# A change to a kernel

A Trainium2 kernel in raw Bass. Each change is traced through the code before it is run; then its result is given, and at the end why.

## The inputs

From the reference program:

~~~python
D_MODEL = 1024
BATCH = 1
SEQ = 1024
DEPTH = 1
ATT_HEADS = 16
ATT_HEAD_DIM = 64
KV_LATENT = 128
IDX_HEADS = 8
IDX_DIM = 64
TOPK_MAX = 256
Q_BLOCK = 128
REL_BUCKETS = 32
REL_MAX_DIST = 128
SSM_INNER = 2 * D_MODEL
SSM_HEAD_DIM = 64
SSM_HEADS = SSM_INNER // SSM_HEAD_DIM
SSM_GROUPS = 4
SSM_HEADS_PER_GROUP = SSM_HEADS // SSM_GROUPS
SSM_STATE = 128
SSM_CONV = 4
SSM_CHUNK = 128
SSM_XBC = SSM_INNER + 2 * SSM_GROUPS * SSM_STATE
FFN_DIM = 2816
FFN_CONV = 3
EPS = 1e-6
IN_SPLITS = (
    ATT_HEADS * ATT_HEAD_DIM,
    KV_LATENT,
    IDX_HEADS * IDX_DIM,
    IDX_DIM,
    IDX_HEADS,
    SSM_INNER,
    SSM_XBC,
    SSM_HEADS,
    D_MODEL,
    D_MODEL,
)
IN_COLS = sum(IN_SPLITS)
MEM_TOKENS = 256
ROPE_THETA = 10000.0
RMS_EPS = 1e-6
NEG_INF = -1e30
MLA_HEADS = 8
Q_LORA = 256
KV_LORA = 128
MLA_NOPE = 64
MLA_ROPE = 32
MLA_QK = MLA_NOPE + MLA_ROPE
MLA_V = 64
MLA_W = MLA_HEADS * MLA_V
DIFF_HEADS = 4
DIFF_D = 32
DIFF_V = 2 * DIFF_D
MEM_HEADS = 4
def setup_inputs(seed=0):
    out = dict(first_inputs(seed))
    for name, value in second_inputs(seed + 1).items():
        if name != "x":
            out[name + "_2"] = value
    return out
def setup_inputs(seed=0):
    import zlib
    import numpy as np
    out = dict(_drawn_inputs(seed))
    spreads = {}
    factors = {'kv_norm': 5.002,
     'conv_ssm_b': 6.474,
     'conv_ffn_b': 7.479,
     'norm_g_2': 8.0,
     'mla_q_norm_g_2': 8.0,
     'mla_kv_norm_g_2': 8.0,
     'mla_qn_g_2': 8.0,
     'mla_kn_g_2': 8.0,
     'diff_qn_g_2': 8.0,
     'diff_kn_g_2': 8.0,
     'diff_lambda_2': 3.97,
     'diff_subln_g_2': 8.0,
     'mem_norm_g_2': 8.0,
     'mem_qn_g_2': 8.0,
     'mem_kn_g_2': 8.0}
    for name, (base, spread) in spreads.items():
        noise = np.random.default_rng([zlib.crc32(name.encode()), seed]).standard_normal(out[name].shape)
        drawn = base * np.exp(spread * noise) if base else spread * noise
        out[name] = __import__('jax').numpy.asarray(drawn.astype(out[name].dtype))
    for name, factor in factors.items():
        out[name] = (out[name] * factor).astype(out[name].dtype)
    return out
~~~

## The kernel

This version passes the check below. Parts that the changes do not touch are left out, as marked.

~~~python
import math
from contextlib import ExitStack
import numpy as np
import concourse.bass as bass
from concourse import mybir
F32 = mybir.dt.float32
BF16 = mybir.dt.bfloat16
I32 = mybir.dt.int32
F32R = mybir.dt.float32r
ALU = mybir.AluOpType
ACT = mybir.ActivationFunctionType
AX = mybir.AxisListType
P = 128
S = 1024
D = 1024
TT = S // P
KT = D // P
EPS = 1e-6
HEADS, HD = 16, 64
LAT = 128
IDXH = 8
TOPK = 256
INNER = 2048
SSMH = 32
GROUPS = 4
HPG = SSMH // GROUPS
CONV = 4
FFN = 2816
FT = FFN // P
XT = (INNER + 2 * GROUPS * 128) // P
O_Q, O_C, O_QI, O_KI, O_WI, O_Z, O_X, O_DT, O_GA, O_GS = (
    0, 1024, 1152, 1664, 1728, 1736, 3784, 6856, 6888, 7912)
BUCKETS, REL_MAX = 32, 128
MEMT = 256
MLAH, NOPE, ROPE, MQK = 8, 64, 32, 96
DH, DD = 8, 32
MEMH = 4
LAM0 = 0.8 - 0.6 * math.exp(-0.3 * 0)
THETA = 10000.0
BIG = 1e30
LOW, TAKEN, SPLIT = -3e38, -3.4e38, -3.2e38
Kf = 1024
W_SLOTS = 8
EXTRA_SLOTS = (12, 13, 14, 15)
def bucket_table():
    n = np.maximum(255 - np.arange(384), 0)
    exact = BUCKETS // 2
    large = exact + (np.log(np.maximum(n, 1).astype(np.float32) / exact)
                     / math.log(REL_MAX / exact) * (BUCKETS - exact)).astype(np.int32)
    b = np.where(n < exact, n, np.minimum(large, BUCKETS - 1))
    out = (b[None, :] == np.arange(BUCKETS)[:, None]).astype(np.float32)
    out[BUCKETS - 1] -= 1.0
    return out
def hybrid_two_blocks(nc, t):
    ctx = ExitStack()
    with ctx:
        def sb(name, shape, dt=F32):
            return ctx.enter_context(nc.sbuf_tensor(name, shape, dt))
        def sem(name):
            return ctx.enter_context(nc.semaphore(name))
        arena_at = -(-nc.sbuf_base // 32) * 32
        arena = sb("arena", [P, 49 * Kf])
        rounded_tiles = {}
        def rounded(off):
            if off not in rounded_tiles:
                rounded_tiles[off] = nc.alloc_sbuf_tensor_at(f"rounded{off}", [P, Kf], F32R,
                                                             offset=arena_at + int(off * Kf) * 4)
            return rounded_tiles[off][:, :]
        def at(off, *shape):
            o, n = int(off * Kf), int(np.prod(shape))
            v = arena[:, o:o + n]
            if len(shape) == 2:
                v = v.rearrange("p (a b) -> p a b", b=shape[1])
            if len(shape) == 3:
                v = v.rearrange("p (a b c) -> p a b c", b=shape[1], c=shape[2])
            return v
        ident = sb("ident", [P, P])
        scan = sb("scan", [P, 4, P])
        tri = scan[:, 0, :]
        after = scan[:, 1, :]
        ones = scan[:, 2, :]
        strip = sb("strip", [P, S], BF16)
        future = scan[:, 3, :]
        decay_out = future.rearrange("p (a b) -> p a b", a=2)
        cols = sb("cols", [P, 4, P])
        rows = sb("rows", [P, 544])
        dtbuf = sb("dtbuf", [P, TT, 2, SSMH])
        dt, adt = dtbuf[:, :, 0, :], dtbuf[:, :, 1, :]
# ... lines 89 to 92 left out
        negmax = sb("negmax", [P, 4])
        rsum = sb("rsum", [P, 8])
        rinv = sb("rinv", [P, 8])
        lam = sb("lam", [P, 8])
        negmax4, rsum4, rinv4 = [[stat[:, 98 + 12 * m + 4 * n:102 + 12 * m + 4 * n] for n in range(3)] for m in range(3)]
        head_gain = sb("head_gain", [P, 2])
        r_dtb, r_alog, r_dskip = rows[:, 0:32], rows[:, 32:64], rows[:, 64:96]
        r_qn, r_kn = rows[:, 96:192], rows[:, 192:288]
        r_dqn, r_dkn = rows[:, 288:320], rows[:, 320:352]
        sub_gain, head_pair = rows[:, 352:353], rows[:, 354:356]
        r_mqn, r_mkn = rows[:, 416:480], rows[:, 480:544]
        ROWS = [("dt_bias", r_dtb), ("a_log", r_alog), ("d_skip", r_dskip),
                ("mla_qn_g_2", r_qn), ("mla_kn_g_2", r_kn), ("diff_qn_g_2", r_dqn),
                ("diff_kn_g_2", r_dkn), ("mem_qn_g_2", r_mqn),
                ("mem_kn_g_2", r_mkn)]
        COLS = [("conv_ssm_w", 0, 0, CONV * XT), ("conv_ssm_b", 0, 96, XT), ("norm_mix", 0, 120, KT),
# ... lines 109 to 111 left out
        COL_ROWS = [128, 88, 88, 44]
        N_CONSTS = len(COLS) + 4
        def dram(name, shape):
            return nc.dram_tensor(name, shape, F32, kind="Internal").ap()
# ... lines 116 to 122 left out
        psum = ctx.enter_context(nc.psum_tensor("psum", [P, 8, 512], F32))
# ... lines 124 to 128 left out
        tile_of, before = {}, {}
        ALL, FOR_SCORES, FOR_TURNED, FOR_SUMS = (0, 8), (0, 4), (4, 7), (7, 8)
        def bank(name, n=1, ring=ALL):
            lo, hi = ring
            b = turn.get(ring, lo)
            b = b if b + n <= hi else lo
            turn[ring] = b + n if b + n < hi else lo
            before[name] = owner[b:b + n]
            used[b] += 1
            owner[b:b + n] = [(b, used[b])] * n
            tile_of[name] = (b, used[b], n)
            return psum_of(name)
        def psum_of(name):
            b, _, n = tile_of[name]
            return psum[:, b, :] if n == 1 else psum[:, b:b + n, :].rearrange("p a b -> p (a b)")
        def full(name):
            return filled[tile_of[name][0]]
        def completed(name):
            return filled[tile_of[name][0]], tile_of[name][1]
        def empty(name):
            return evacuated[tile_of[name][0]]
        def written(name):
            return evacuated[tile_of[name][0]], tile_of[name][1] + 1
        def vacated(name, k=0):
            b, count = before[name][k]
            return evacuated[b], count + 1
# ... lines 155 to 161 left out
        def slot_at(i):
            return 41 + i if i < W_SLOTS else EXTRA_SLOTS[i - W_SLOTS]
        def weight(name, pieces, gate=0, split=False, extra=None):
            n = 2 if split else 1
            i = next_slot[0]
# ... lines 167 to 178 left out
        def loaded(name):
            i, count = weights[name]
            return wslot_in[i], count
        def weight_at(name, n):
            base = at(slot_at(weights[name][0]), Kf)
            return base[:, 0:(Kf // n) * n].rearrange("p (a b) -> p a b", b=n)
        def split(name):
            return weights_split, split_order.index(name) + 1
        def parts_at(name, n):
            i = weights[name][0]
            return [rounded(slot_at(s))[:, 0:(Kf // n) * n].rearrange("p (a b) -> p a b", b=n) for s in (i + 1, i)]
        def kp(ap):
            return ap.rearrange("(k p) n -> p k n", p=P)
        w_in = kp(t["w_in"][0])
        w_in2 = kp(t["w_in_2"][0])
        def w_cols(name, w, k0, kn, lo, n, gate=0, split=False):
            weight(name, [(kn, n, 0, n, w[:, k0:k0 + kn, lo:lo + n])], gate, split)
        def w_wide(name, w, kn, lo, n, gate=0, split=False):
            for k in range(0, kn, 2):
                w_cols((name, k), w, k, 2, lo, n, gate, split)
# ... lines 199 to 201 left out
        C_N = LAT + IDXH + SSMH
# ... lines 203 to 238 left out
        for c, (lo, n) in enumerate(IN2):
# ... lines 240 to 263 left out
        hT_out = sem("hT_out")
        attT_out = sem("attT_out")
        bias_out = sem("bias_out")
        bias_in = sem("bias_in")
        dt_steps = sem("dt_steps")
        z_in = sem("z_in")
        step_made = sem("step_made")
        decay_made = sem("decay_made")
        state_decayed = sem("state_decayed")
        gated = sem("gated")
        ynorm = sem("ynorm")
        back_in = [sem(f"back_in{i}") for i in range(6)]
        x_again = sem("x_again")
# ... lines 277 to 330 left out
        PT_STEP = 384
# ... lines 332 to 335 left out
        def pT1_columns(u, b):
            d = b - 4 * (u["i"] // 4)
            start = (2048 + d * PT_STEP if u["i"] >= 4 else d * PT_STEP) if d >= 0 else b * 512
            return pT1[u["i"] // 4] + start / Kf
# ... lines 340 to 342 left out
        def xbc_at(j):
            return xsT[:, j, :] if j < 16 else bT[:, j - 16, :] if j < 20 else cT[:, j - 20, :]
        xdt = [at(0 + 2 * n, INNER) for n in range(2)]
        yb = [at(4 + 2 * n, INNER) for n in range(2)]
        state = at(8, INNER)
        zc = at(10, INNER)
        mix = [at(14 + n, S) for n in range(2)]
        step = [at(40 + n, S) for n in range(2)]
        xds = [at(42 + 0.5 * n, 512) for n in range(2)]
        btok = [at(43 + 0.5 * n, 512) for n in range(2)]
        cbm = [at(44 + 0.5 * n, 512) for n in range(2)]
        junk = at(45.5, 512)
        yhi, ylo = [[rounded(off + k) for k in range(2 * KT)] for off in (0, 16)]
        attTd = at(0, KT, S)
        ahi, alo = [[rounded(off + k) for k in range(KT)] for off in (16, 0)]
        mergedT = at(32, KT, S)
        mhi, mlo = [[rounded(off + k) for k in range(KT)] for off in (24, 32)]
        gate = at(40, S)
# ... lines 361 to 391 left out
        squared_n = {}
        def chain(name, col, width, by_act=False):
            stat_n[name] = len(stat_n) + 1
            stat_at[name] = (col, width)
# ... lines 396 to 427 left out
        def high(name):
            return high_made, part_order.index(name) + 1
        def parts(name):
            return parts_made, part_order.index(name) + 1
        def down_step(c, k):
            return c * (FT - 1) + k + 1
        def stat_of(name, k=None):
            col, width = stat_at[name]
            return stat[:, col:col + width] if k is None else stat[:, col + k:col + k + 1]
        def rooted(name):
            return rstd_ready, stat_n[name]
        def bc(ap, n, axis=2):
            shape = list(ap.shape)
            return ap.unsqueeze(axis).broadcast_to(shape[:axis] + [n] + shape[axis:])
        block = ctx.enter_context(nc.Block())
        def chunks(n):
            return [(lo, min(n, lo + 512)) for lo in range(0, n, 512)]
        def unit(ph, i, nk, q, k, v, **more):
            return dict(ph=ph, i=i, nk=nk, q=q, k=k, v=v, **more)
# ... lines 447 to 479 left out
        def first_map(u):
            return u["ph"] == "d" and u["m"] % 2 == 0
        def sweep_of(u):
            return "PV", u["ph"], u["h"], u["i"] // 4
# ... lines 484 to 486 left out
        T_LAG, PV_LAG = 5, 7
# ... lines 488 to 497 left out
        def probs_slot(n):
            return n % 6 if n < N_MLA else 6 + (n - N_MLA) % 8
        def held_by(s):
            return s - 6 if 6 <= s < N_MLA else s - 8 if s >= N_MLA + 8 else None
        def sweep_before(n):
            done = [m for m in sweeps2 if m < n and subs2[m]["i"] // 4 == subs2[n]["i"] // 4]
            return sweep_of(subs2[done[-1]]) if done else None
# ... lines 505 to 509 left out
        def last_group(u):
            return (u["nk"] - 1) // 4
        def end_phase(eng):
            eng.drain()
            eng.sem_inc(phase_done, 1)
        @block.tensor
        def _(pe):
            def mm(out, lhsT, rhs, start=True, stop=True):
                return pe.matmul(out, lhsT, rhs, start=start, stop=stop)
            def tr(out, src):
                n = src.shape[0]
                return pe.transpose(out, src, ident[0:n, 0:n])
            def four(name, blocks, ring=ALL):
                out = bank(name, 1, ring)
                pe.wait_ge(*vacated(name))
                for n, src in enumerate(blocks):
                    last = tr(out[:, n * P:(n + 1) * P], src)
                last.then_inc(full(name), 1)
# ... lines 528 to 553 left out
            def three(out, whigh, wlow, xhigh, xlow, first, last):
                mm(out, whigh, xlow, first, False)
                mm(out, whigh, xhigh, False, False)
                return mm(out, wlow, xhigh, False, last)
# ... lines 558 to 609 left out
            def norm_tiles(key, src, n0, tiles, before=None):
                for tt in tiles:
                    pe.wait_ge(scaled, n0 + tt + 1)
                    for half in range(2):
                        four((key, tt, half), [src[:, tt % 2, (4 * half + n) * P:(4 * half + n + 1) * P] for n in range(4)])
# ... lines 615 to 663 left out
            def keys_twice(h, half):
                name = ("kk", h, half)
                out = bank(name, 1, FOR_SCORES)
                pe.wait_ge(*vacated(name))
                pe.wait_ge(uk_doubled, h + 1)
                mm(out, uk_twice[h % 2], ckvT[:, half * 512:half * 512 + 512]).then_inc(full(name), 1)
            for half in range(2):
                keys_twice(0, half)
            for tt in range(TT):
                for half in range(2):
                    out = bank(("v", tt, half))
                    pe.wait_ge(*vacated(("v", tt, half)))
                    mm(out, ckvT[:, tt * P:(tt + 1) * P], uvT[:, half * 512:half * 512 + 512]).then_inc(full(("v", tt, half)), 1)
            for s in range(STEPS1):
                if s < N1:
# ... lines 679 to 684 left out
                    for lo, hi in chunks(u["nk"] * P):
                        k_high, k_low = u["k"](lo, hi)
                        mm(out[:, lo:hi], u["q"], k_high, True, False)
                        last = mm(out[:, lo:hi], u["q"], k_low, False, True)
                    last.then_inc(full(name), 1)
                if s in keys_at1:
                    keys_twice(*keys_at1[s])
# ... lines 692 to 699 left out
                if s in summing_at1:
# ... lines 701 to 714 left out
                    if s in summed_at1:
                        last.then_inc(full(name), 1)
            end_phase(pe)
            for j in range(XT):
# ... lines 719 to 721 left out
            def ssd_front(c):
                here = slice(c * P, (c + 1) * P)
                for g in range(GROUPS):
                    four(("xt", c, g), [xsT[:, 4 * g + n, here] for n in range(4)])
                four(("bt", c), [bT[:, n, here] for n in range(GROUPS)])
                out = bank(("cb", c))
                pe.wait_ge(*vacated(("cb", c)))
                for g in range(GROUPS):
                    last = mm(out[:, g * P:(g + 1) * P], bT[:, g, here], cT[:, g, here])
                last.then_inc(full(("cb", c)), 1)
                out = bank(("ea", c))
                pe.wait_ge(*vacated(("ea", c)))
                mm(out[:, 0:SSMH], tri[:, :], adt[:, c, :])
                mm(out[:, SSMH:2 * SSMH], ones[:, :], adt[:, c, :]).then_inc(full(("ea", c)), 1)
            def ssd_carry(c, g):
                here = slice(c * P, (c + 1) * P)
                pe.wait_ge(*written(("st", c - 1, g)))
                out = bank(("yo", c, g))
                pe.wait_ge(*vacated(("yo", c, g)))
                mm(out, cT[:, g, here], state[:, g * 512:(g + 1) * 512]).then_inc(full(("yo", c, g)), 1)
            def ssd_tail(n):
                c, g = n // GROUPS, n % GROUPS
                pe.wait_ge(*written(("sg", c, g)))
                out = bank(("yd", c, g))
                pe.wait_ge(*vacated(("yd", c, g)))
                for h in range(HPG):
                    lo = (HPG * g + h) * 64
                    last = mm(out[:, h * 64:h * 64 + 64], mix[n % 2][:, h * P:(h + 1) * P], xdt[c % 2][:, lo:lo + 64])
                last.then_inc(full(("yd", c, g)), 1)
                if c < TT - 1:
                    pe.wait_ge(*written(("bt", c)))
                    out = bank(("st", c, g))
                    pe.wait_ge(*vacated(("st", c, g)))
                    mm(out, btok[c % 2][:, g * P:(g + 1) * P], xds[n % 2]).then_inc(full(("st", c, g)), 1)
            NG = TT * GROUPS
            for n in range(NG + 4):
                c, g = n // GROUPS, n % GROUPS
                if n < NG:
                    if g == 0:
                        ssd_front(c)
                    if c:
                        ssd_carry(c, g)
                    pe.wait_ge(step_made, n + 1)
                    out = bank(("sg", c, g), 2)
                    pe.wait_ge(*vacated(("sg", c, g)))
                    pe.wait_ge(*vacated(("sg", c, g), 1))
                    for lo, hi in chunks(S):
                        last = mm(out[:, lo:hi], after, step[n % 2][:, lo:hi])
                    last.then_inc(full(("sg", c, g)), 1)
                if 1 <= n <= NG:
                    ssd_tail(n - 1)
                if n >= 4 and (n - 4) % GROUPS == 3:
                    cc = (n - 4) // GROUPS
                    pe.wait_ge(ynorm, cc + 1)
# ... lines 776 to 796 left out
            def memory():
# ... lines 798 to 804 left out
                for tt in range(2):
                    out = bank(("mem", tt))
                    pe.wait_ge(*vacated(("mem", tt)))
                    for k in range(KT):
                        last = mm(out, memT[:, k, tt * P:(tt + 1) * P], ws[k // 2][:, k % 2, :], k == 0, k == KT - 1)
                    last.then_inc(full(("mem", tt)), 1)
                for k in range(0, 8, 2):
                    spent_by[("mem", k)] = completed(("mem", 1))
            for c in range(2):
# ... lines 814 to 816 left out
                for k in range(FT):
# ... lines 818 to 822 left out
                    for tt in range(TT):
# ... lines 824 to 826 left out
                        if k == FT - 1:
                            last.then_inc(full(("dn", c, tt)), 1)
                    if k == FT - 1:
                        spent_by[(("dn", c), k - 1)] = completed(("dn", c, TT - 1))
# ... lines 831 to 939 left out
            def row_ap(name):
                a = t[name][0] if len(t[name].shape) > 1 else t[name]
                return a.rearrange("(k p) -> k p", p=P) if len(a.shape) == 1 else a.rearrange("j (k p) -> (j k) p", p=P)
# ... lines 943 to 955 left out
            def relative_bias():
                sp.wait_ge(*written("bias"))
                src = bias_row[0:HEADS, :].unsqueeze(1).broadcast_to([HEADS, P, 384])
                sp.dma_start(bias_d, src).then_inc(bias_out, 16)
                sp.wait_ge(bias_out, 16)
                src = bass.AP(bias_d.tensor, P - 1, [[384 - 1, P], [P * 384, HEADS], [1, 256]])
                sp.dma_start(biasT, src).then_inc(bias_in, 16)
            def gate_rows():
                sp.wait_ge(phase_done, 4 * 3)
                for c in range(TT):
                    if c:
                        sp.wait_ge(gated, GROUPS * c)
                    sp.dma_start(zc, z_d[c * P:(c + 1) * P, :]).then_inc(z_in, 16)
            def branch_inputs():
                sp.wait_ge(*completed(("so", 0, KT - 1)))
                sp.dma_start(attTd.rearrange("p k s -> p (k s)"), attT_d).then_inc(back_in[1], 16)
            def tokens_again():
                sp.wait_ge(phase_done, 4 * 1)
                sp.dma_start(hT.rearrange("p k s -> p (k s)"), hT_d).then_inc(back_in[0], 16)
            def residual():
                sp.wait_ge(*completed(("ao", KT - 1)))
                sp.dma_start(x1E, t["x"][0].rearrange("(a p) n -> p a n", p=P)).then_inc(x_again, 16)
            def mla_weights():
                sp.wait_ge(phase_done, 4 * 8)
                sp.dma_start(wuq, kp(t["w_uq_2"][0])).then_inc(w_small_in, 16)
                sp.dma_start(wukv, t["w_ukv_2"][0]).then_inc(w_small_in, 16)
# ... lines 982 to 999 left out
        def _(pool):
            def power(*names):
                for name in names:
                    pool.wait_ge(mean_ready, stat_n[name])
                    v = stat_of(name)
                    pool.tensor_tensor(out=v, in0=v, in1=neghalf[:, 0:1].broadcast_to(list(v.shape)),
                                       op=ALU.pow).then_inc(rstd_ready, 1)
            def split_weights(*names):
                for name in names:
                    n = 416 if name[0] == ("in2", 0) else P
                    raw = weight_at(name, n)
                    high_part, low_part = parts_at(name, n)
                    pool.wait_ge(*loaded(name))
                    pool.tensor_copy(high_part, raw)
                    pool.drain()
                    pool.tensor_tensor(out=low_part, in0=raw, in1=high_part.bitcast(F32),
                                       op=ALU.subtract).then_inc(weights_split, 1)
            for m, value in ((head_gain, 1.0), (ident, 0.0), (tri, 1.0), (after, 1.0), (ones, 1.0), (strip, 0.0), (future, 0.0),
                             (neghalf, -0.5)):
                pool.memset(m if m is future else m[:, :], value)
            pool.drain()
            pool.affine_select(out=ident[:, :], in_=ident[:, :], compare_op=ALU.not_equal, fill=1.0, base=0,
                               pattern=[[-1, P]], channel_multiplier=1)
            pool.affine_select(out=tri[:, :], in_=tri[:, :], compare_op=ALU.is_ge, fill=0.0, base=0,
                               pattern=[[1, P]], channel_multiplier=-1)
            pool.affine_select(out=after[:, :], in_=after[:, :], compare_op=ALU.is_gt, fill=0.0, base=0,
                               pattern=[[-1, P]], channel_multiplier=1)
            pool.affine_select(out=strip[:, S - P:S], in_=strip[:, S - P:S], compare_op=ALU.is_ge, fill=BIG, base=0,
                               pattern=[[-1, P]], channel_multiplier=1)
            pool.affine_select(out=future, in_=future, compare_op=ALU.is_ge, fill=LOW, base=0,
                               pattern=[[-1, P]], channel_multiplier=1)
            pool.drain()
            pool.sem_inc(consts_made, 1)
            power(*[("x", i) for i in range(TT)], "ckv")
            split_weights(*[("q", j) for j in range(8)])
            split_weights(*[(("z", c), k) for c in range(4) for k in range(0, 8, 2)])
            split_weights(*[("gate", g, j) for g in range(2) for j in range(KT)])
            end_phase(pool)
# ... lines 1038 to 1044 left out
                    split_weights(("x", h // 4 - 1))
            end_phase(pool)
            split_weights(*[("x", j) for j in range(3, XT)])
            end_phase(pool)
            pool.wait_ge(phase_done, 4 * 3)
            NG = TT * GROUPS
            for n in range(NG + 5):
                c, g = n // GROUPS, n % GROUPS
                if n < NG:
                    if n >= 2:
                        pool.wait_ge(*completed(("sg", (n - 2) // GROUPS, (n - 2) % GROUPS)))
                    pool.tensor_tensor(out=step[n % 2].rearrange("p (h l) -> p h l", l=P), in0=bc(tri[:, :], HPG, 1),
                                       in1=bc(adt[:, c, HPG * g:HPG * (g + 1)], P), op=ALU.mult).then_inc(step_made, 1)
                m = n - 2
                if GROUPS <= m < NG - GROUPS:
                    c, g = m // GROUPS, m % GROUPS
                    h = state[:, g * 512:(g + 1) * 512].rearrange("p (h c) -> p h c", h=HPG)
                    pool.wait_ge(*completed(("yo", c, g)))
                    pool.wait_ge(*written(("ea", c)))
# ... lines 1064 to 1120 left out
        def _(act):
            def copy(out, name, src=None, func=ACT.Copy, scale=1.0):
                act.wait_ge(*completed(name))
                src = psum_of(name) if src is None else src
                act.activation(out, src, func, scale=scale).then_inc(empty(name), 1)
            def high_part(out, src):
                return act.activation(out, src, ACT.Copy).then_inc(high_made, 1)
            def square_sum(name, src, junk, k=None):
                act.drain()
                ins = act.activation(junk, src, ACT.Square, accum_out=stat_of(name, k))
                return ins
            def scale_tile(name, key, src, buf, tt, first=False):
                if not first and tt >= 2:
                    act.wait_ge(*completed((key, tt - 2, 1)))
                act.wait_ge(*rooted(name))
                r = stat_of(name)
                act.activation(buf[:, tt % 2, :], src, ACT.Copy, scale=r).then_inc(scaled, 1)
            junkA = at(18, D)
            for n in range(TT + 2):
# ... lines 1140 to 1207 left out
            def key_highs(h, half):
                act.wait_ge(*completed(("kk", h, half)))
                act.activation(kshi[h % 2][:, half * 512:half * 512 + 512], psum_of(("kk", h, half)),
                               ACT.Copy).then_inc(key_high[half], 1)
            def query_highs(h):
                r, j = 64 * (h % 2), h // 2
                act.activation(qstack[h % 2][r:r + 64, :], qT[r:r + 64, j, :], ACT.Copy).then_inc(query_high, 1)
            for half in range(2):
                key_highs(0, half)
# ... lines 1217 to 1258 left out
            for j in range(XT):
                act.wait_ge(*written(("xc", j)))
                act.activation(xbc_at(j), xbc_at(j), ACT.Silu)
            end_phase(act)
            act.wait_ge(phase_done, 4 * 3)
            NG = TT * GROUPS
            for n in range(NG + 4):
                c, g = n // GROUPS, n % GROUPS
                if n < NG:
                    if g == 0:
                        copy(btok[c % 2], ("bt", c))
                        if c >= 3:
                            act.wait_ge(*written(("yo", c - 2, GROUPS - 1)))
                        if c >= 2:
                            act.wait_ge(*written(("st", c - 2, GROUPS - 1)))
                        copy(decay_out[:, c % 2, :], ("ea", c), psum_of(("ea", c))[:, 0:2 * SSMH], ACT.Exp)
                    act.wait_ge(*completed(("sg", c, g)))
                    segments = psum_of(("sg", c, g))
                    act.activation(segments, segments, ACT.Exp).then_inc(decay_made, 1)
                m = n - 2
                if 0 <= m < NG:
# ... lines 1280 to 1282 left out
                    if gg == GROUPS - 1:
                        ins.then_inc(squared, 1)
                if n >= 6 and (n - 6) % GROUPS == 0:
                    cc = (n - 6) // GROUPS
                    act.wait_ge(*rooted(("ssd", cc)))
                    for gg in range(GROUPS):
                        y = yb[cc % 2][:, gg * 512:(gg + 1) * 512]
                        ins = act.activation(y, y, ACT.Copy, scale=stat_of(("ssd", cc), gg))
                    ins.then_inc(ynorm, 1)
                if n >= 7 and (n - 7) % GROUPS == 0:
                    cc = (n - 7) // GROUPS
                    for q in range(4):
                        act.wait_ge(*completed(("yt", cc, q)))
                        src = psum_of(("yt", cc, q))
                        for m in range(4):
                            ins = act.activation(yT[:, 4 * q + m, cc * P:(cc + 1) * P], src[:, m * P:(m + 1) * P], ACT.Copy,
                                                 scale=cols[:, 1, 4 * q + m:4 * q + m + 1])
                        ins.then_inc(empty(("yt", cc, q)), 1)
            end_phase(act)
            act.wait_ge(phase_done, 4 * 4)
            def gate_again(n):
                act.dma_start(gate, gate_d[n // KT, n % KT]).then_inc(gate_in, 16)
# ... lines 1305 to 1476 left out
                        act.sem_inc(empty(("S", g)), 1)
# ... lines 1478 to 1492 left out
        def _(dve):
            def tt_(out, a, b, op):
                return dve.tensor_tensor(out=out, in0=a, in1=b, op=op)
            def stt(out, a, scalar, b, op0, op1):
                return dve.scalar_tensor_tensor(out=out, in0=a, scalar=scalar, in1=b, op0=op0, op1=op1)
            def mean(name, n):
                v = stat_of(name)
                dve.tensor_scalar(v, v, 1.0 / n, EPS, ALU.mult, ALU.add).then_inc(mean_ready, 1)
            def heads(ap, n):
                return ap.rearrange("p (h c) -> p h c", h=n)
            def with_gain(key, dst, m, col, tiles):
                for tt in tiles:
                    for half in range(2):
                        dve.wait_ge(*completed((key, tt, half)))
                        src = psum_of((key, tt, half)).rearrange("p (a b) -> p a b", b=P)
                        g = cols[:, m, col + 4 * half:col + 4 * half + 4]
                        tt_(dst[:, 4 * half:4 * half + 4, tt * P:(tt + 1) * P], src, bc(g, P), ALU.mult).then_inc(empty((key, tt, half)), 1)
            def low_part(name, out, src, high_part):
                dve.wait_ge(*high(name))
                return tt_(out, src, high_part.bitcast(F32), ALU.subtract).then_inc(parts_made, 1)
# ... lines 1513 to 1596 left out
            def key_lows(h, half):
                here = slice(half * 512, half * 512 + 512)
                dve.wait_ge(key_high[half], h + 1)
                tt_(kslo[h % 2][:, here], psum_of(("kk", h, half)), kshi[h % 2][:, here].bitcast(F32),
                    ALU.subtract).then_inc(empty(("kk", h, half)), 1)
            def query_lows(h):
                r, j = 64 * (h % 2), h // 2
                other = 64 - r
                q_high = qstack[h % 2][r:r + 64, :].bitcast(F32)
                dve.wait_ge(query_high, h + 1)
                tt_(qstack[h % 2][other:other + 64, :], qT[r:r + 64, j, :], q_high, ALU.subtract).then_inc(stack_ready, 1)
# ... lines 1608 to 1610 left out
            for tt in range(TT):
                for half in range(2):
                    dve.wait_ge(*completed(("v", tt, half)))
                    dve.tensor_copy(v[:, 4 * half:4 * half + 4, tt * P:(tt + 1) * P],
                                    psum_of(("v", tt, half)).rearrange("p (a b) -> p a b", b=P)).then_inc(empty(("v", tt, half)), 1)
            dve.wait_ge(bias_in, 16)
            for s in range(STEPS1):
# ... lines 1618 to 1625 left out
                if s < N1:
# ... lines 1627 to 1636 left out
                    dve.tensor_tensor_reduce(
                        out=probs1[s % len(probs1)][:, 0:w], in0=out[:, 0:w], in1=u["mask"], scale=1.0, scalar=3e38,
                        op0=ALU.add, op1=ALU.min, accum_out=negmax[:, s % 4:s % 4 + 1]).then_inc(empty(name), 1)
                if s - 2 in keys_at1:
                    key_lows(*keys_at1[s - 2])
# ... lines 1642 to 1648 left out
            for j in range(XT):
# ... lines 1650 to 1653 left out
                for m in (2, 1, 0):
                    dve.drain()
                    ins = stt(a[:, 3 - m:S], u[:, 0:S - 3 + m], cols[:, 0, m * XT + j:m * XT + j + 1], a[:, 3 - m:S],
                              ALU.mult, ALU.add)
                ins.then_inc(empty(("xc", j)), 1)
            end_phase(dve)
            dve.wait_ge(phase_done, 4 * 3)
            NG = TT * GROUPS
            tri4 = bc(tri[:, :], GROUPS, 1)
            def ssd_front(c):
                for g in range(GROUPS):
                    dve.wait_ge(*completed(("xt", c, g)))
                    src = heads(psum_of(("xt", c, g)), HPG)
                    span = slice(g * 512, (g + 1) * 512)
                    hs_ = slice(HPG * g, HPG * (g + 1))
                    if g == 0 and c >= 2:
                        dve.wait_ge(*completed(("yt", c - 2, 3)))
                    tt_(heads(yb[c % 2][:, span], HPG), src, bc(r_dskip[:, hs_], 64), ALU.mult)
                    tt_(heads(xdt[c % 2][:, span], HPG), src, bc(dt[:, c, hs_], 64), ALU.mult).then_inc(empty(("xt", c, g)), 1)
                dve.wait_ge(*completed(("cb", c)))
                tt_(heads(cbm[c % 2], GROUPS), heads(psum_of(("cb", c)), GROUPS), tri4, ALU.mult).then_inc(empty(("cb", c)), 1)
                dve.drain()
            def ssd_carry(c, g):
                dve.wait_ge(*written(("ea", c)))
                dve.wait_ge(*completed(("yo", c, g)))
                y = heads(psum_of(("yo", c, g)), HPG)
                tt_(y, y, bc(decay_out[:, c % 2, HPG * g:HPG * (g + 1)], 64), ALU.mult)
                dve.drain()
                y = yb[c % 2][:, g * 512:(g + 1) * 512]
                tt_(y, y, psum_of(("yo", c, g)), ALU.add).then_inc(empty(("yo", c, g)), 1)
            def ssd_mix(n):
                c, g = n // GROUPS, n % GROUPS
                dve.wait_ge(decay_made, n + 1)
                e, m = heads(psum_of(("sg", c, g)), HPG), heads(mix[n % 2], HPG)
                tail = e[:, :, P - 1:P].broadcast_to([P, HPG, 64])
                if c < TT - 1:
                    if n >= 2:
                        dve.wait_ge(*completed(("st", (n - 2) // GROUPS, (n - 2) % GROUPS)))
                    tt_(heads(xds[n % 2], HPG), heads(xdt[c % 2][:, g * 512:(g + 1) * 512], HPG), tail, ALU.mult)
                    dve.drain()
                tt_(m, e, bc(cbm[c % 2][:, g * P:(g + 1) * P], HPG, 1), ALU.mult).then_inc(empty(("sg", c, g)), 1)
            def ssd_tail(n):
                c, g = n // GROUPS, n % GROUPS
                span = slice(g * 512, (g + 1) * 512)
                y = yb[c % 2][:, span]
                dve.wait_ge(*completed(("yd", c, g)))
                tt_(y, y, psum_of(("yd", c, g)), ALU.add).then_inc(empty(("yd", c, g)), 1)
                h = state[:, span]
                if c < TT - 1:
                    dve.wait_ge(*completed(("st", c, g)))
                    if c:
                        dve.wait_ge(state_decayed, n - GROUPS + 1)
                    src = psum_of(("st", c, g))
                    (tt_(h, h, src, ALU.add) if c else dve.tensor_copy(h, src)).then_inc(empty(("st", c, g)), 1)
                dve.drain()
            for n in range(NG + 3):
                c, g = n // GROUPS, n % GROUPS
                if n >= 6 and (n - 6) % GROUPS == 0:
                    cc = (n - 6) // GROUPS
                    dve.wait_ge(squared, squared_n[("ssd", cc)])
                    mean(("ssd", cc), INNER // GROUPS)
                if n < NG:
                    if g == 0:
                        ssd_front(c)
                    if c:
                        ssd_carry(c, g)
                    ssd_mix(n)
                if 1 <= n <= NG:
                    ssd_tail(n - 1)
            end_phase(dve)
            dve.wait_ge(phase_done, 4 * 4)
            for k in range(2 * KT):
                low_part(("y", k), ylo[k], yT[:, k, :], yhi[k])
            for j in range(KT):
                m = mergedT[:, j, :]
                dve.wait_ge(*written(("so", 0, j)))
                dve.wait_ge(*completed(("so", 1, j)))
                tt_(m, m, psum_of(("so", 1, j)), ALU.add).then_inc(empty(("so", 1, j)), 1)
                dve.drain()
                dve.wait_ge(gate_in, 16 * (j + 1))
# ... lines 1734 to 1737 left out
            for j in range(KT + 1):
                if j < KT:
                    m = mergedT[:, j, :]
                    dve.wait_ge(gate_in, 16 * (KT + j + 1))
                    dve.wait_ge(*completed(("ao", j)))
                    tt_(gate, gate, psum_of(("ao", j)), ALU.mult).then_inc(empty(("ao", j)), 1)
                    dve.drain()
                    tt_(m, m, gate, ALU.add).then_inc(merged_ready, 1)
                if j >= 1:
                    low_part(("m", j - 1), mlo[j - 1], mergedT[:, j - 1, :], mhi[j - 1])
            end_phase(dve)
            def add_to(x, key, c, tt):
                part = x[:, tt, c * 512:(c + 1) * 512]
                dve.wait_ge(*completed((key, c, tt)))
                tt_(part, part, psum_of((key, c, tt)), ALU.add).then_inc(empty((key, c, tt)), 1)
            dve.wait_ge(x_again, 16)
            for tt in range(TT):
# ... lines 1755 to 1767 left out
            def gate_times_value(j):
                dve.wait_ge(silu_made, j + 1)
                tt_(actT[:, j, :], actT[:, j, :], accF[j % 2], ALU.mult)
            for j in range(FT):
                pair = [(actT[:, j, :], ("ug", j), j), (accF[j % 2], ("uv", j), FT + j)]
                for a, name, ch in pair:
# ... lines 1774 to 1779 left out
                    for m in (1, 0):
                        if m == 0:
                            dve.drain()
                        ins = stt(a[:, 2 - m:S], u[:, 0:S - 2 + m], cols[:, 2, 44 * m + ch:44 * m + ch + 1], a[:, 2 - m:S],
                                  ALU.mult, ALU.add)
                    ins.then_inc(empty(name), 1)
            dve.drain()
            gate_times_value(FT - 1)
# ... lines 1788 to 1892 left out
            def rotate(x, tt, n, tmp):
                c = cosb[:, tt, :].unsqueeze(1).unsqueeze(1).broadcast_to([P, n, 2, 16])
                s = sinb[:, tt, :].unsqueeze(1).unsqueeze(1).broadcast_to([P, n, 2, 16])
                tm = tmp[:, 0:n * 32].rearrange("p (h a c) -> p h a c", a=2, c=16)
                tt_(tm, x, s, ALU.mult)
                tt_(x, x, c, ALU.mult)
                dve.drain()
                tt_(x[:, :, 0, :], x[:, :, 0, :], tm[:, :, 1, :], ALU.subtract)
                return tt_(x[:, :, 1, :], x[:, :, 1, :], tm[:, :, 0, :], ALU.add)
# ... lines 1902 to 1940 left out
            def head_squares(tt):
                for n, (key, name, w) in enumerate((("mq", ("uq", tt), MQK), ("mk", ("ukv", tt), 128))):
                    squares = psum_of(name)[:, 0:MLAH * w].rearrange("p (h c) -> p h c", c=w)[:, :, 0:MQK]
                    dve.wait_ge(sq_made, 2 * tt + n + 1)
                    dve.reduce_sum(stat_of((key, tt)), squares, axis=AX.X).then_inc(empty(name), 1)
                    dve.drain()
                    mean((key, tt), MQK)
# ... lines 1948 to 2042 left out
_INS = ["x", "rel_bias", "norm_mix", "w_in", "kv_norm", "w_uk", "w_uv", "conv_ssm_w", "conv_ssm_b", "dt_bias",
# ... lines 2044 to 2047 left out
def kernel(**inputs):
    import concourse.bacc as bacc
    from concourse.bass_utils import run_bass_kernel_spmd
    nc = bacc.Bacc("TRN2", target_bir_lowering=False, num_devices=1)
    arrays = {name: np.ascontiguousarray(inputs[name]) for name in _INS}
    arrays["buckets"] = bucket_table()
    t = {name: nc.dram_tensor(f"in_{name}", a.shape, mybir.dt.from_np(a.dtype), kind="ExternalInput").ap()
         for name, a in arrays.items()}
    t["out"] = nc.dram_tensor("out_0", (1, S, D), F32, kind="ExternalOutput").ap()
    hybrid_two_blocks(nc, t)
    r = run_bass_kernel_spmd(nc, [{f"in_{name}": a for name, a in arrays.items()}], core_ids=[0])
    return r.results[0]["out_0"]
~~~

## The check

Each version is built for the chip and then run in the instruction-level simulator with its race detector on. The run must end, and the outputs must be finite and agree with the reference within bounds. A version can fail by a data race, a semaphore race, a deadlock, NaN or inf, wrong values, a read of memory that it has not written, or a refusal by the build. The simulator fills memory that was never written with NaN and refuses most reads of bytes that still belong to an earlier tile.

## Change 1, to the kernel above

~~~diff
--- before.py
+++ after.py
@@ -77,7 +77,6 @@
         ident = sb("ident", [P, P])
         scan = sb("scan", [P, 4, P])
         tri = scan[:, 0, :]
-        after = scan[:, 1, :]
         ones = scan[:, 2, :]
         strip = sb("strip", [P, S], BF16)
         future = scan[:, 3, :]
@@ -96,6 +95,7 @@
         lam = sb("lam", [P, 8])
         negmax4, rsum4, rinv4 = [[stat[:, 98 + 12 * m + 4 * n:102 + 12 * m + 4 * n] for n in range(3)] for m in range(3)]
         head_gain = sb("head_gain", [P, 2])
+        own_head = scan[:, 1, 0:SSMH].rearrange("p (a b) -> p a b", b=HPG)
         r_dtb, r_alog, r_dskip = rows[:, 0:32], rows[:, 32:64], rows[:, 64:96]
         r_qn, r_kn = rows[:, 96:192], rows[:, 192:288]
         r_dqn, r_dkn = rows[:, 288:320], rows[:, 320:352]
@@ -267,6 +267,9 @@
         bias_in = sem("bias_in")
         dt_steps = sem("dt_steps")
         z_in = sem("z_in")
+        adt_spread = sem("adt_spread")
+        cum_high = sem("cum_high")
+        own_rows = sem("own_rows")
         step_made = sem("step_made")
         decay_made = sem("decay_made")
         state_decayed = sem("state_decayed")
@@ -347,11 +350,13 @@
         state = at(8, INNER)
         zc = at(10, INNER)
         mix = [at(14 + n, S) for n in range(2)]
-        step = [at(40 + n, S) for n in range(2)]
+        spread = [rounded(off) for off in (12, 13, 40, 41)]
+        adt4 = at(45, TT, 4, SSMH)
+        cum_late, cum_early = [[rounded(46)[:, P * n:P * (n + 1)] for n in ns] for ns in ((0, 1), (2, 3))]
         xds = [at(42 + 0.5 * n, 512) for n in range(2)]
         btok = [at(43 + 0.5 * n, 512) for n in range(2)]
         cbm = [at(44 + 0.5 * n, 512) for n in range(2)]
-        junk = at(45.5, 512)
+        junk = at(46.5, 512)
         yhi, ylo = [[rounded(off + k) for k in range(2 * KT)] for off in (0, 16)]
         attTd = at(0, KT, S)
         ahi, alo = [[rounded(off + k) for k in range(KT)] for off in (16, 0)]
@@ -733,6 +738,10 @@
                 pe.wait_ge(*vacated(("ea", c)))
                 mm(out[:, 0:SSMH], tri[:, :], adt[:, c, :])
                 mm(out[:, SSMH:2 * SSMH], ones[:, :], adt[:, c, :]).then_inc(full(("ea", c)), 1)
+            def ssd_cumulate(c):
+                out = bank(("cu", c))
+                pe.wait_ge(*vacated(("cu", c)))
+                mm(out[:, 0:P], adt4[:, c, :, :].rearrange("p a b -> p (a b)"), tri).then_inc(full(("cu", c)), 1)
             def ssd_carry(c, g):
                 here = slice(c * P, (c + 1) * P)
                 pe.wait_ge(*written(("st", c - 1, g)))
@@ -754,6 +763,8 @@
                     pe.wait_ge(*vacated(("st", c, g)))
                     mm(out, btok[c % 2][:, g * P:(g + 1) * P], xds[n % 2]).then_inc(full(("st", c, g)), 1)
             NG = TT * GROUPS
+            pe.wait_ge(adt_spread, 1)
+            ssd_cumulate(0)
             for n in range(NG + 4):
                 c, g = n // GROUPS, n % GROUPS
                 if n < NG:
@@ -761,12 +772,16 @@
                         ssd_front(c)
                     if c:
                         ssd_carry(c, g)
+                    if g == 1 and c < TT - 1:
+                        ssd_cumulate(c + 1)
+                    if c == 0:
+                        pe.wait_ge(own_rows, g + 1)
                     pe.wait_ge(step_made, n + 1)
                     out = bank(("sg", c, g), 2)
                     pe.wait_ge(*vacated(("sg", c, g)))
                     pe.wait_ge(*vacated(("sg", c, g), 1))
                     for lo, hi in chunks(S):
-                        last = mm(out[:, lo:hi], after, step[n % 2][:, lo:hi])
+                        last = mm(out[:, lo:hi], cum_early[c % 2], spread[g][:, lo:hi])
                     last.then_inc(full(("sg", c, g)), 1)
                 if 1 <= n <= NG:
                     ssd_tail(n - 1)
@@ -1014,7 +1029,7 @@
                     pool.drain()
                     pool.tensor_tensor(out=low_part, in0=raw, in1=high_part.bitcast(F32),
                                        op=ALU.subtract).then_inc(weights_split, 1)
-            for m, value in ((head_gain, 1.0), (ident, 0.0), (tri, 1.0), (after, 1.0), (ones, 1.0), (strip, 0.0), (future, 0.0),
+            for m, value in ((head_gain, 1.0), (ident, 0.0), (tri, 1.0), (ones, 1.0), (strip, 0.0), (future, 0.0),
                              (neghalf, -0.5)):
                 pool.memset(m if m is future else m[:, :], value)
             pool.drain()
@@ -1022,12 +1037,13 @@
                                pattern=[[-1, P]], channel_multiplier=1)
             pool.affine_select(out=tri[:, :], in_=tri[:, :], compare_op=ALU.is_ge, fill=0.0, base=0,
                                pattern=[[1, P]], channel_multiplier=-1)
-            pool.affine_select(out=after[:, :], in_=after[:, :], compare_op=ALU.is_gt, fill=0.0, base=0,
-                               pattern=[[-1, P]], channel_multiplier=1)
             pool.affine_select(out=strip[:, S - P:S], in_=strip[:, S - P:S], compare_op=ALU.is_ge, fill=BIG, base=0,
                                pattern=[[-1, P]], channel_multiplier=1)
             pool.affine_select(out=future, in_=future, compare_op=ALU.is_ge, fill=LOW, base=0,
                                pattern=[[-1, P]], channel_multiplier=1)
+            pool.drain()
+            for r in range(0, P, SSMH):
+                pool.tensor_copy(scan[r:r + SSMH, 1, 0:SSMH], ident[r:r + SSMH, r:r + SSMH])
             pool.drain()
             pool.sem_inc(consts_made, 1)
             power(*[("x", i) for i in range(TT)], "ckv")
@@ -1048,13 +1064,20 @@
             end_phase(pool)
             pool.wait_ge(phase_done, 4 * 3)
             NG = TT * GROUPS
+            pool.tensor_copy(adt4[:, :, 0:2, :], bc(adt, 2, 2))
+            pool.tensor_scalar(adt4[:, :, 2:4, :], bc(adt, 2, 2), -1.0, None, ALU.mult).then_inc(adt_spread, 1)
+            for m in range(2):
+                pool.memset(cum_early[m][0:64, :].bitcast(F32), 1.0)
             for n in range(NG + 5):
                 c, g = n // GROUPS, n % GROUPS
                 if n < NG:
-                    if n >= 2:
-                        pool.wait_ge(*completed(("sg", (n - 2) // GROUPS, (n - 2) % GROUPS)))
-                    pool.tensor_tensor(out=step[n % 2].rearrange("p (h l) -> p h l", l=P), in0=bc(tri[:, :], HPG, 1),
-                                       in1=bc(adt[:, c, HPG * g:HPG * (g + 1)], P), op=ALU.mult).then_inc(step_made, 1)
+                    if n >= GROUPS:
+                        pool.wait_ge(*completed(("sg", c - 1, g)))
+                    if g == 0:
+                        pool.wait_ge(*written(("cu", c)))
+                    pool.tensor_tensor(out=spread[g][0:64, :].rearrange("p (h l) -> p h l", l=P),
+                                       in0=bc(cum_late[c % 2][0:64, :].bitcast(F32), HPG, 1),
+                                       in1=bc(own_head[0:64, g, :], P), op=ALU.mult).then_inc(step_made, 1)
                 m = n - 2
                 if GROUPS <= m < NG - GROUPS:
                     c, g = m // GROUPS, m % GROUPS
@@ -1262,9 +1285,20 @@
             end_phase(act)
             act.wait_ge(phase_done, 4 * 3)
             NG = TT * GROUPS
+            def cumulated_highs(c):
+                act.wait_ge(*completed(("cu", c)))
+                src = psum_of(("cu", c))
+                act.activation(cum_late[c % 2][0:64, :], src[0:64, 0:P], ACT.Copy)
+                act.activation(cum_early[c % 2][64:P, :], src[64:P, 0:P], ACT.Copy).then_inc(cum_high, 1)
+            cumulated_highs(0)
+            for g in range(GROUPS):
+                act.activation(spread[g][64:P, :].rearrange("p (h l) -> p h l", l=P), bc(own_head[64:P, g, :], P),
+                               ACT.Copy).then_inc(own_rows, 1)
             for n in range(NG + 4):
                 c, g = n // GROUPS, n % GROUPS
                 if n < NG:
+                    if g == 2 and c < TT - 1:
+                        cumulated_highs(c + 1)
                     if g == 0:
                         copy(btok[c % 2], ("bt", c))
                         if c >= 3:
@@ -1691,7 +1725,7 @@
                         dve.wait_ge(*completed(("st", (n - 2) // GROUPS, (n - 2) % GROUPS)))
                     tt_(heads(xds[n % 2], HPG), heads(xdt[c % 2][:, g * 512:(g + 1) * 512], HPG), tail, ALU.mult)
                     dve.drain()
-                tt_(m, e, bc(cbm[c % 2][:, g * P:(g + 1) * P], HPG, 1), ALU.mult).then_inc(empty(("sg", c, g)), 1)
+                stt(m, e, 1.0, bc(cbm[c % 2][:, g * P:(g + 1) * P], HPG, 1), ALU.min, ALU.mult).then_inc(empty(("sg", c, g)), 1)
             def ssd_tail(n):
                 c, g = n // GROUPS, n % GROUPS
                 span = slice(g * 512, (g + 1) * 512)
@@ -1706,8 +1740,17 @@
                     src = psum_of(("st", c, g))
                     (tt_(h, h, src, ALU.add) if c else dve.tensor_copy(h, src)).then_inc(empty(("st", c, g)), 1)
                 dve.drain()
+            def cumulated_lows(c):
+                src = psum_of(("cu", c))
+                dve.wait_ge(cum_high, c + 1)
+                for x, lo in ((cum_late[c % 2], 32), (cum_early[c % 2], 96)):
+                    ins = tt_(x[lo:lo + 32, :], src[lo:lo + 32, 0:P], x[lo:lo + 32, :].bitcast(F32), ALU.subtract)
+                ins.then_inc(empty(("cu", c)), 1)
+            cumulated_lows(0)
             for n in range(NG + 3):
                 c, g = n // GROUPS, n % GROUPS
+                if g == 3 and c < TT - 1:
+                    cumulated_lows(c + 1)
                 if n >= 6 and (n - 6) % GROUPS == 0:
                     cc = (n - 6) // GROUPS
                     dve.wait_ge(squared, squared_n[("ssd", cc)])
~~~

### Trace

1. The hunks in order.
 - `after` goes; `own_head` takes `scan[:, 1, 0:32]` as [P, 4, 8].
 - New semaphores `adt_spread`, `cum_high`, `own_rows`.
 - `step` (40, 41) becomes four `spread` tiles at 12, 13, 40, 41; `adt4` sits at 45..46, four [P,128] `cum` tiles at 46..46.5, and `junk` moves to 46.5..47.
 - PE: `ssd_cumulate(c)` takes a bank `("cu", c)` on ring ALL, before the loop for c=0 and at g==1 for c+1; `sg` multiplies `cum_early[c % 2]` by `spread[g]`.
 - Pool: `own_head` blocks are copied from `ident`; `adt4` and the ones rows are filled; the top halves of `spread` are written.
 - ACT: `cumulated_highs` before the loop and at g==2; the bottom halves of `spread`.
 - DVE: `cumulated_lows` before the loop and at g==3; `stt` with min 1.0 replaces the product with `cbm`.

2. Arithmetic. `adt4[:, c]` is [128 tokens, 128], and `tri[k,l]` is 1 for l >= k, so row r of `cu` holds the running sum for head r%32, with its own sign in rows 0..63 and negated in 64..127. Rows 0:32 and 64:96 keep the rounded high part, and rows 32:64 and 96:128 are replaced by the low part. `sg[m,(h,l)]` is then 1·cum[h,l] − cum[h,m], since `own_head` picks row 8g+h in each 32-row block. The old sum over m < k <= l is the same number for l >= m. For l < m the old value was 0. The new one may be positive, and its exponential is limited by `ALU.min` with 1.0 before the `tri`-masked `cbm` zeroes it. `tail` uses l = 127, which is never in that region. Whether Exp overflows there depends on `dt` and `a_log`, whose draws are not printed; the min turns +inf into 1 anyway.

3. Memory. `zc` is 10..12 and `mix` 14..16, so 12 and 13 are clear of the named SSD buffers; `cbm` ends at 45, where `adt4` (8·4·32 = 1024 words) begins. Could a weight load land in 46, 12 or 13 during this phase? `slot_at` gives 46 to slot 5 and 12, 13 to slots 8, 9. The calls of `weight` that give the gate are left out, so this stays open.

4. Producers of the new operands. `own_head` comes from `ident` after `pool.drain()`, and a second drain precedes `consts_made`. `cum_early[m][0:64]` is memset before the first `spread` write, and PE waits `step_made` n+1; the Trainium skill's PSUM page calls the GpSimd queue strict FIFO, so the later completion stands behind the memset on each core. The bottom half of `spread[g]` is covered by `own_rows` g+1, which also follows ACT's high copy for c=0. The lows reach PE through Pool: `pool.wait_ge(*written(("cu", c)))` waits for DVE's increment after both low writes. Rewriting `spread[g]` waits `completed(("sg", c - 1, g))`.

5. Operand rules. DVE reads one PSUM input in `cumulated_lows`, with starts at 32 and 96 on both sides, and Pool touches only SBUF. Both `sg` operands are F32R tiles. No illegal operand is visible here.

6. The `cu` bank. Its single evacuation is `ins.then_inc(empty(("cu", c)), 1)` in `cumulated_lows`. For c+1 this is issued at the top of DVE iteration g==3, while PE allocates at g==1. Does PE return to that bank before DVE gets there? Let `cu(1)` take bank x in iteration n=1. c is 0, so no `yo` is allocated.
 - n=1: `cu(1)` x; `sg(0,1)` x+1, x+2; then `ssd_tail(0)`: `yd(0,0)` x+3, `st(0,0)` x+4.
 - n=2: `sg(0,2)` x+5, x+6; then `ssd_tail(1)`: `yd(0,1)` x+7, `st(0,1)` x+8, which is x again in a ring of eight.
 No other allocation comes between: `yt` needs n >= 4 and `ssd_front` needs g==0.

7. The wrap can skip bank 7 when a two-bank `sg` would start there, so those cases need their own count. With x=6, the first `sg` moves to 0,1, `yd` 2, `st` 3, `sg` 4,5, and `yd(0,1)` takes 6 = x. With x=2: `sg` 3,4, `yd` 5, `st` 6, the second `sg` moves to 0,1, and `yd(0,1)` takes 2 = x. In every other case `st(0,1)` takes x. So one of `yd(0,1)`, `st(0,1)` always takes over the bank of `cu(1)`, whatever `turn` was at the start.

8. The waits on each side. PE, in `ssd_tail(1)`, runs `pe.wait_ge(*vacated(...))`, which asks `evacuated[x]` for the count of `cu(1)` plus one. That is the very threshold `written(("cu", 1))` names, so DVE must have run `cumulated_lows(1)`. DVE at n=2 runs `ssd_mix(2)`, which `sg(0,2)` and ACT's Exp allow, then `ssd_tail(1)`, with `dve.wait_ge(*completed(("yd", c, g)))` and, as 0 < TT−1, `dve.wait_ge(*completed(("st", c, g)))` for (0,1). Only after that does n=3 begin with `cumulated_lows(1)`.

9. Can either engine get past? DVE runs its program in order, so the low pass for chunk 1 cannot precede `ssd_tail(1)`. PE's matmul into the bank stands behind its own wait, and `full` is incremented only by that matmul. ACT has run `cumulated_highs(1)` at n=2 and raised `cum_high` to 2, but it never increments `empty(("cu", 1))`. Pool only waits. The cycle is closed: PE needs DVE's evacuation of `cu(1)`, and DVE needs PE's `yd(0,1)` or `st(0,1)`.

10. The opening chunk and a middle chunk, briefly. `cu(0)` is drained by `cumulated_lows(0)` before the DVE loop, so it does not block. For c=3, `yo(c,2)` adds one bank, so without a skip `yd(c,1)` is the one that returns to x; the same cycle would recur there. The run never gets that far.

11. Weighing. Possible weight-slot overlap at 46, 12 and 13 rests on unseen lines, and overflow in the masked triangle is limited by the min. The bank cycle at n=2 follows from printed lines, does not depend on timing and holds for every starting bank. The forecast is that PE and DVE stop in chunk 0 of the SSD loop, waiting on each other for ever.

Verdict before the run: it deadlocks (chance of passing: 4 in 100).

### Result

The version produced NaN or inf.

~~~text
NonfiniteError: dt.float32@psum_set+2560:[[4096, 128], [1, 1024]]_acted has 3453 nonfinite elements, 2.634429931640625%
~~~

## Trying a fix

The message says a ScalarE result of 128 by 1024 at PSUM element 2560, the start of bank 5, has 3453 nonfinite elements; 3453/131072 is the printed 2.634429931640625%. Only a two-bank `sg` tile fits: ACT's in-place `Exp`. `cum[h,l] - cum[h,m]` is positive for l < m, where the removed `after` product gave 0; past about 88 its exponential is inf. `ALU.min` with 1.0 comes after `Exp`, too late, contrary to steps 2 and 11. The exponent must be capped at 0 first; DVE can do so in PSUM at the head of `ssd_mix`, where it already waits for this tile. Steps 6 to 9 also hold: `cumulated_lows(c + 1)` at g==3 closes a bank cycle, so it moves to g==2, before `ssd_tail(n - 1)`.

~~~diff
--- before.py
+++ after.py
@@ -271,4 +271,5 @@
         cum_high = sem("cum_high")
         own_rows = sem("own_rows")
+        exponent_capped = sem("exponent_capped")
         step_made = sem("step_made")
         decay_made = sem("decay_made")
@@ -1307,5 +1308,5 @@
                             act.wait_ge(*written(("st", c - 2, GROUPS - 1)))
                         copy(decay_out[:, c % 2, :], ("ea", c), psum_of(("ea", c))[:, 0:2 * SSMH], ACT.Exp)
-                    act.wait_ge(*completed(("sg", c, g)))
+                    act.wait_ge(exponent_capped, n + 1)
                     segments = psum_of(("sg", c, g))
                     act.activation(segments, segments, ACT.Exp).then_inc(decay_made, 1)
@@ -1718,4 +1719,7 @@
             def ssd_mix(n):
                 c, g = n // GROUPS, n % GROUPS
+                dve.wait_ge(*completed(("sg", c, g)))
+                exponents = psum_of(("sg", c, g))
+                dve.tensor_scalar(exponents, exponents, 0.0, None, ALU.min).then_inc(exponent_capped, 1)
                 dve.wait_ge(decay_made, n + 1)
                 e, m = heads(psum_of(("sg", c, g)), HPG), heads(mix[n % 2], HPG)
@@ -1750,5 +1754,5 @@
             for n in range(NG + 3):
                 c, g = n // GROUPS, n % GROUPS
-                if g == 3 and c < TT - 1:
+                if g == 2 and c < TT - 1:
                     cumulated_lows(c + 1)
                 if n >= 6 and (n - 6) % GROUPS == 0:
~~~

Every exponent reaches `Exp` at 0 or below, so no inf arises, and the wanted triangle keeps its nonpositive sums. The new order is PE, DVE, ACT, DVE, with one increment per n. At g==2 the low pass needs only ACT's high pass at the head of that iteration, so PE can reuse the `cu` bank, even for `sg(c, 2)`. The risks are one more semaphore and weight loads into 12, 13 or 46, whose gates are left out. Chance of passing: 73 in 100.

The patched version passed the check.

The run confirms the patched version as a whole; it was not run on a chip. The cap and the move to g == 2 were not tested apart, and no run showed the hang. The cap cures the inf at its source. It gives up an overlap: Exp of `sg` n can no longer start before DVE reaches `ssd_mix(n)`. `ALU.min` with 1.0 is now needless. Waits for weight slots at 46, 12 and 13 remain unseen.

## Why change 1 failed

The printed check lists "NaN or inf" as a failure, and the message shows that it is applied to an activation's output in PSUM, not to the final outputs alone. Before the change the factor `after` against `tri`-masked `step` kept the sum for l < m empty, so Exp gave 1 there.

The second rule: on two engines that run in program order, a tile's evacuation has to stand before any wait for work that reuses its bank or is queued behind that reuse. The passing kernel had no `cu` tile, so this cycle came with the change.

On a chip the inf itself would likely do no damage: min makes it 1, the masked `cbm` makes that 0, and `tail` uses column 127, which is never masked. The bank cycle of the trace would still hang the failing version (not run).

The trace in hindsight. Step 2 went wrong: "the min turns +inf into 1 anyway". It reached the right region and the right sign, then judged only the final value. ACT writes Exp back into `segments` before DVE's `stt` runs; the very presence of `ALU.min` with 1.0 signalled that values above 1 were expected. Step 11 repeats the error with "limited by the min".

The count in steps 6 to 9 holds on recounting: from `cu(1)` at x, `st(0,1)` is the ninth bank, or `yd(0,1)` returns to x after a skip. DVE reaches `cumulated_lows(1)` only after waiting for both. No run shows that hang: the failing version stopped at an inf first. The forecast of step 11 therefore named a fault that the run did not reach.

The patched version does not have the second fault: `cumulated_lows(1)` runs at the top of DVE's n=2, ahead of `ssd_tail(1)`, and needs only the high pass with which ACT opens its own n=2.

To carry over. When a masked sum before an Exp is replaced by a difference of running sums that can grow large there, bound the exponent in the masked half before the Exp. A min or mask applied afterwards does not satisfy a check that refuses inf on the way.
